# A change to a kernel

A Trainium2 kernel in raw Bass. Each change is traced through the code before it is run; then its result is given, and at the end why.

## The inputs

From the reference program:

~~~python
D_MODEL = 1024
BATCH = 1
SEQ = 256
DEPTH = 2
GRID_W = 64
CTX_LEN = 256
N_MIXERS = 2
N_ATT_LAYERS = (DEPTH + 1) // 2
N_MLSTM_LAYERS = DEPTH // 2
ATT_HEADS = 8
ATT_KV_HEADS = 2
ATT_GROUP = ATT_HEADS // ATT_KV_HEADS
ATT_HEAD_DIM = D_MODEL // ATT_HEADS
ROPE_PAIRS_PER_AXIS = ATT_HEAD_DIM // 4
ROPE_THETA = 10000.0
Q_BLOCK = 128
MLSTM_HEADS = 4
MLSTM_V_DIM = D_MODEL // MLSTM_HEADS
MLSTM_QK_DIM = MLSTM_V_DIM // 2
MLSTM_CONV_W = 3
MLSTM_CHUNK = 64
D_FF = 2816
N_MOD = 9
DEEPNORM_ALPHA = (2.0 * DEPTH) ** 0.25
DEEPNORM_BETA = (8.0 * DEPTH) ** -0.25
LN_EPS = 1e-5
RMS_EPS = 1e-6
CHUNK = 64
EPS = 1e-6
GN_EPS = 1e-5
RET_HEADS = 8
RET_DK = 64
RET_DV = 64
RET_W = RET_HEADS * RET_DV
ROPE_BASE = 10000.0
DSA_HEADS = 8
DSA_DH = 64
DSA_W = DSA_HEADS * DSA_DH
DSA_RQ = 256
DSA_RKV = 128
IDX_HEADS = 8
IDX_DIM = 32
TOPK_MAX = 256
MEM_LEN = 256
MEM_HEADS = 4
MEM_DH = 128
MEM_W = MEM_HEADS * MEM_DH
REL_BUCKETS = 32
REL_MAX_DIST = 128
D_FF_2 = 4 * D_MODEL
def setup_inputs(seed=0):
    out = dict(first_inputs(seed))
    for name, value in second_inputs(seed + 1).items():
        if name != "x":
            out[name + "_2"] = value
    return out
def setup_inputs(seed=0):
    import zlib
    import numpy as np
    out = dict(_drawn_inputs(seed))
    spreads = {}
    factors = {'ada_b': 2.786,
     'att_q_gain': 8.0,
     'att_k_gain': 8.0,
     'ml_conv_b': 8.0,
     'ml_norm_g': 7.874,
     'norm1_2': 3.007,
     'q_norm_2': 4.32,
     'kv_norm_2': 8.0,
     'mem_norm_2': 8.0,
     'norm2_2': 4.031,
     'final_norm_2': 5.664}
    for name, (base, spread) in spreads.items():
        noise = np.random.default_rng([zlib.crc32(name.encode()), seed]).standard_normal(out[name].shape)
        drawn = base * np.exp(spread * noise) if base else spread * noise
        out[name] = __import__('jax').numpy.asarray(drawn.astype(out[name].dtype))
    for name, factor in factors.items():
        out[name] = (out[name] * factor).astype(out[name].dtype)
    return out
~~~

## The kernel

This version passes the check below. Parts that the changes do not touch are left out, as marked.

~~~python
from contextlib import ExitStack
import numpy as np
import concourse.bass as bass
from concourse import mybir
F32 = mybir.dt.float32
F32R = mybir.dt.float32r
BF16 = mybir.dt.bfloat16
ALU = mybir.AluOpType
ACT = mybir.ActivationFunctionType
AX = mybir.AxisListType
P = 128
D = 1024
KD = D // P
# ... lines 14 to 29 left out
SPLIT = 4
UNIT = 2 * 512
# ... lines 32 to 66 left out
class Group:
    def __init__(self, index, units, unit0, done):
        self.index, self.half, self.units, self.unit0, self.done = index, index % 2, units, unit0, done
class Unit:
    def __init__(self, place, tile):
        self.place, self.tile = place, tile
def at(value, i=None, step=1):
    return value if i is None else i * step + value
def build(nc, stream_of, w_of, first_w, consts, late, small, decay, onehot, cond, xin, memin, scratch, out):
    ctx = ExitStack()
    with ctx:
# ... lines 78 to 86 left out
        w_hi = ctx.enter_context(nc.sbuf_tensor("w_hi", [P, SPLIT, UNIT], F32R))
        w_lo = ctx.enter_context(nc.sbuf_tensor("w_lo", [P, SPLIT, UNIT], F32R))
# ... lines 89 to 96 left out
        MOD = sb("mod", 288)
        COND = L[:, 0:2048].rearrange("p (c k) -> p c k", c=2)
        JUNK = L[:, 2048:2560].bitcast(BF16)
        psum = [ctx.enter_context(nc.psum_tensor(f"half{h}", [P, 4, 512], F32)) for h in range(2)]
# ... lines 101 to 106 left out
        def tiles(buf, a, n, t):
            return buf[:, a:a + n * t].rearrange("p (n t) -> p n t", n=n)
# ... lines 109 to 111 left out
        banks_free = [sem("banks_free0"), sem("banks_free1")]
# ... lines 113 to 116 left out
        first_in = [sem(f"first_in{n}") for n in range(4)]
# ... lines 118 to 125 left out
        units = []
        def mod_unit():
            layer, tile = divmod(count["tiles"], N_MOD * KD)
            stream.append((("ada_w", layer), None, [(P * tile, P)]))
            count["tiles"] += 1
            return count["tiles"] - 1
        def linear(weight, k_rows, cols, tiles_between=0):
            n = k_rows // 256
            g = Group(count["groups"], n, len(units), None)
            for u in range(n):
                stream.append((weight, u, cols))
                place = len(stream) - 1
                units.append(Unit(place, mod_unit() if u < tiles_between else None))
            count["groups"] += 1
            return g
        def small_group():
            count["small"] += 1
            g = Group(count["groups"], 0, None, count["small"])
            count["groups"] += 1
            return g
        def claim(pe, g, i=None):
            if g.index >= 2:
                pe.wait_ge(banks_free[g.half], at(g.index // 2, i))
        def complete(eng, g, i=None):
            if g.units:
                eng.wait_ge(unit_used, at(g.unit0 + g.units, i, 8))
            else:
                eng.wait_ge(small_done, g.done)
        def evacuated(eng, g):
            eng.wait_ge(banks_free[g.half], g.index // 2 + 1)
        def split_hi(act, n, i=None, per=(0, 0)):
            r, to = units[n].place, n % SPLIT
            act.wait_ge(unit_full[r % RING], at(16 * (r // RING + 1), i, 16 * per[1] // RING))
            if n >= SPLIT:
                act.wait_ge(unit_used, at(n - SPLIT + 1, i, per[0]))
            act.copy(w_hi[:, to, :], ring[:, r % RING, :]).then_inc(hi_ready, 1)
        def dot_tile(dve, place, tile, i=None, per=(0, 0), tile_step=0):
            for c in range(2):
                col = 2 * tile + c
                to = MOD[:, col:col + 1] if i is None else MOD[:, bass.ds(i * (2 * tile_step) + col, 1)]
                dve.drain()
                if c == 0:
# ... lines 168 to 179 stand in the diff
        def advance_hi(act, g, loop=None):
            for n in ahead(g):
                split_hi(act, n, *(loop or ())[0:2])
        def advance_lo(dve, g, loop=None):
            for n in ahead(g):
                split_lo(dve, n, *(loop or ()))
        def loop_steps(groups, passes):
            n0, step = groups[0].unit0, groups[0].units + groups[1].units
            places = units[n0 + step].place - units[n0].place
            first = [units[n0 + SPLIT + m] for m in range(step)]
            tiles = 0
            if first[0].tile is not None and passes > 1:
                tiles = units[n0 + SPLIT + step].tile - first[0].tile
            assert places % RING == 0 and step % SPLIT == 0
            for p in range(passes):
                for m, u in enumerate(first):
                    v = units[n0 + SPLIT + p * step + m]
                    assert v.place == u.place + p * places
                    assert v.tile == (None if u.tile is None else u.tile + p * tiles)
            return (step, places), tiles
        def use_units(pe, g, product, i=None, per=(0, 0), ready=None):
            claim(pe, g, i)
            for u in range(g.units):
                n = g.unit0 + u
                r = units[n].place
                pe.wait_ge(unit_free[r % RING], at(r // RING + 1, i, per[1] // RING))
                for kk in range(2):
                    k = 2 * u + kk
                    if ready and k % ready[2] == 0:
                        pe.wait_ge(sig(ready[0]).sem, ready[1] + k // ready[2] + 1)
                    part = slice(512 * kk, 512 * kk + 512)
                    ins = product(w_hi[:, n % SPLIT, part], w_lo[:, n % SPLIT, part], k, k == 0, k == 2 * g.units - 1)
                ins.then_inc(unit_used, 1)
        def three(to, wh, wl, xh, xl, first, last, **how):
            nc.tensor.matmul(to, wh, xh, start=first, stop=False, **how)
            nc.tensor.matmul(to, wh, xl, start=False, stop=False, **how)
            return nc.tensor.matmul(to, wl, xh, start=False, stop=last, **how)
        def into_tiles(g, xh, xl, t, banks=4):
            def product(wh, wl, k, first, last):
                for b in range(banks):
                    c = slice(b * P, (b + 1) * P)
                    ins = three(psum[g.half][:, b, 0:t], wh[:, c], wl[:, c], xh[:, k, :], xl[:, k, :], first, last)
                return ins
            return product
        def into_rows(g, xh, xl, tok_tiles):
            def product(wh, wl, k, first, last):
                for b in range(tok_tiles):
                    c = slice(b * P, (b + 1) * P)
                    ins = three(psum[g.half][:, b, :], xh[:, k, c], xl[:, k, c], wh, wl, first, last)
                return ins
            return product
        def mods(layer):
            return MOD[:, 144 * layer:144 * layer + 144].rearrange("p (n c) -> p n c", c=2)
        def finish_mods(dve, layer, n, kind):
            a = CONST_AT["ada_b"][0] + 144 * layer + 16 * n
            m, b = MOD[:, 144 * layer + 16 * n:144 * layer + 16 * n + 16], C[:, a:a + 16]
# ... lines 236 to 246 left out
        def modulate_hi(act, mod, shift, t, modded, before):
            h, xh, _ = view(t)
            act.wait_ge(sig("mods_ready").sem, modded)
            if before is None:
                act.wait_ge(x_in, 16)
            for k in range(KD):
                if before:
                    act.wait_ge(sig("normed").sem, before.normed - KD + k + 1)
                times, plus = operand_of(mod, shift, before)
# ... lines 256 to 258 left out
        def shift_and_scale(dve, layer, shift, norm_col=None):
            finish_mods(dve, layer, shift, "shift")
            finish_mods(dve, layer, shift + 1, "scale")
            if norm_col is not None:
                g, b = (C[:, CONST_AT[n][0] + norm_col:CONST_AT[n][0] + norm_col + KD] for n in ("ln_g", "ln_b"))
                scale, shift_ = mods(layer)[:, 8 * (shift + 1):8 * (shift + 2), :], mods(layer)[:, 8 * shift:8 * (shift + 1), :]
                for to, x in ((NORM_TIMES, g), (NORM_PLUS, b)):
                    dve.tensor_tensor(to, scale, x.rearrange("p (k o) -> p k o", o=1).broadcast_to([P, KD, 2]), ALU.mult)
                dve.tensor_scalar(RES_TIMES, g, ALPHA, None, ALU.mult)
                dve.tensor_scalar(RES_PLUS, b, ALPHA, None, ALU.mult)
                dve.drain()
                dve.tensor_tensor(NORM_PLUS, NORM_PLUS, shift_, ALU.add)
            dve.drain().then_inc(sig("mods_ready").sem, 1)
        NORM_TIMES, NORM_PLUS = (EX[:, a:a + 16].rearrange("p (k c) -> p k c", c=2) for a in (1024, 1040))
        RES_TIMES, RES_PLUS = EX[:, 1056:1064], EX[:, 1064:1072]
        def operand_of(mod, shift, before):
            if before:
                return NORM_TIMES, NORM_PLUS
            return mod[:, 8 * (shift + 1):8 * (shift + 2), :], mod[:, 8 * shift:8 * (shift + 1), :]
        def modulate_lo(dve, mod, shift, t, planned, before):
            h, xh, xl = view(t)
            if before is None:
                dve.wait_ge(x_in, 16)
            for k in range(KD + 1):
                if before and k < KD:
                    before.scale(dve, k)
                if k:
                    dve.drain()
                    dve.wait_ge(sig("operand_hi").sem, planned - KD + k)
                    split_lo_part(dve, xl[:, k - 1, :], EX[:, 512 * ((k - 1) % 2):512 * ((k - 1) % 2) + t],
                                  xh[:, k - 1, :]).then_inc(sig("operand_ready").sem, 1)
                if k < KD:
                    if before:
                        dve.drain()
                    times, plus = operand_of(mod, shift, before)
# ... lines 294 to 299 stand in the diff
                    dve.tensor_scalar(h[:, k, :], h[:, k, :], RES_TIMES[:, k:k + 1], RES_PLUS[:, k:k + 1], ALU.mult, ALU.add)
            else:
                dve.tensor_scalar(h, h, ALPHA, None, ALU.mult)
            dve.drain()
        def add_gated(dve, g, mod, gate, tile0, t, signal=None):
            h = view(t)[0]
            advance_lo(dve, g)
            complete(dve, g)
            for b in range(4):
                for n, at_ in segs(t):
                    k = tile0 + b
                    ins = dve.scalar_tensor_tensor(h[:, k, at_], psum[g.half][:, b, at_], mod[:, 8 * gate + k, n:n + 1],
                                                   h[:, k, at_], ALU.mult, ALU.add)
                if tile0:
                    ins.then_inc(sig("residual_ready").sem, 1)
            if tile0:
                dve.drain().then_inc(banks_free[g.half], 1)
            else:
                ins.then_inc(banks_free[g.half], 1)
        class LayerNorm:
            def __init__(s, layer, n, t, to=None, mods_after=None):
                s.t, s.to, s.col, s.mods_after = t, to, 24 * layer + 8 * n, mods_after
                s.mean, s.var = small_group(), small_group()
                s.residual = sig("residual_ready").plan(4)
                s.centered = sig("centered").plan(KD)
                s.squared = sig("squared").plan(KD)
                s.std = sig("std_ready").plan()
                s.normed = sig("normed").plan(KD)
                s.rstd = BIG[:, 0:t]
            def tensor(s, pe):
                h = view(s.t)[0]
                sq = tiles(SQ, 0, KD, 512)
                claim(pe, s.mean)
                for k in range(KD):
                    if k >= 4:
# ... lines 335 to 342 left out
            def vector(s, dve):
                h = view(s.t)[0]
                if s.mods_after:
                    shift_and_scale(dve, *s.mods_after, s.col)
# ... lines 347 to 357 left out
            def affine(s, dve, k):
                h = view(s.t)[0]
                a, b = CONST_AT["ln_g"][0] + s.col + k, CONST_AT["ln_b"][0] + s.col + k
# ... lines 361 to 366 left out
                    act.activation(sq[:, k, 0:s.t], h[:, k, :], ACT.Square).then_inc(sig("squared").sem, 1)
                complete(act, s.var)
                act.activation(s.rstd, psum[s.var.half][:, 0, 0:s.t], ACT.Sqrt, bias=eps5,
                               scale=1.0).then_inc(sig("std_ready").sem, 1)
                act.drain().then_inc(banks_free[s.var.half], 1)
        class HalfFfn:
            def __init__(s, layer, n, t, before, to=None, tiles_up=0, tiles_down=(0, 0), mods_after=None):
                s.layer, s.n, s.t, s.before = layer, n, t, before
                s.mod, s.shift = mods(layer), 6 * n
                s.modded = sig("mods_ready").plan()
                s.hi = sig("operand_hi").plan(KD)
                s.operand = sig("operand_ready").plan(KD)
                s.stage0 = sig("silu_ready").planned
                for name in ("silu_ready", "gated_ready", "hidden_hi"):
                    sig(name).plan(11)
                s.lo0 = sig("tmp_free").planned
                sig("tmp_free").plan(12)
                s.up = [linear(("ffn_w_in", layer, n), D, [(256 * g, 256), (D_FF + 256 * g, 256)], tiles_up) for g in range(11)]
                s.down = [linear(("ffn_w_out", layer, n), D_FF, [(512 * g, 512)], tiles_down[g]) for g in range(2)]
                s.norm = LayerNorm(layer, 2 * n, t, to, mods_after)
                s.hh, s.hl = tiles(BIGR, 0, KF, t), tiles(ARR, 0, KF, t)
                s.tmp = EX[:, 0:2 * t].rearrange("p (n t) -> p n t", n=2)
            def tensor(s, pe):
                _, xh, xl = view(s.t)
                per, _ = loop_steps(s.up, 5)
                def product(g):
                    return into_tiles(g, xh, xl, s.t)
                with pe.Fori(0, 5) as i:
                    for j, g in enumerate(s.up[0:2]):
                        use_units(pe, g, product(g), i, per, None if j else ("operand_ready", s.operand - KD, 1))
                use_units(pe, s.up[10], product(s.up[10]))
                for n, g in enumerate(s.down):
                    use_units(pe, g, into_tiles(g, s.hh, s.hl, s.t), ready=None if n else ("tmp_free", s.lo0 + 1, 2))
                s.norm.tensor(pe)
# ... lines 401 to 406 stand in the diff
                    act.wait_ge(sig("tmp_free").sem, at(s.lo0 + n + 1, i, 2))
                    act.activation(s.tmp, psum[g.half][:, 0:2, 0:s.t], ACT.Silu).then_inc(sig("silu_ready").sem, 1)
                    act.wait_ge(sig("gated_ready").sem, at(s.stage0 + n + 1, i, 2))
                    act.copy(s.hh[:, to, :], s.tmp).then_inc(sig("hidden_hi").sem, 1)
                with act.Fori(0, 5) as i:
                    for j, g in enumerate(s.up[0:2]):
                        silu(g, j, bass.ds(i * 4 + 2 * j, 2), i)
                silu(s.up[10], 10, slice(20, 22))
                for g in s.down:
                    advance_hi(act, g)
                s.norm.scalar(act)
# ... lines 418 to 423 stand in the diff
                    dve.tensor_tensor(s.tmp, s.tmp, psum[g.half][:, 2:4, 0:s.t], ALU.mult).then_inc(sig("gated_ready").sem, 1)
                    dve.drain().then_inc(banks_free[g.half], 1)
                    dve.wait_ge(sig("hidden_hi").sem, at(s.stage0 + n + 1, i, 2))
                    split_lo_part(dve, s.hl[:, to, :], s.tmp, s.hh[:, to, :]).then_inc(sig("tmp_free").sem, 1)
                dve.drain().then_inc(sig("tmp_free").sem, 1)
                with dve.Fori(0, 5) as i:
                    for j, g in enumerate(s.up[0:2]):
                        times_u(g, j, bass.ds(i * 4 + 2 * j, 2), i)
                times_u(s.up[10], 10, slice(20, 22))
                finish_mods(dve, s.layer, s.shift + 2, "half")
                for n, g in enumerate(s.down):
                    add_gated(dve, g, s.mod, s.shift + 2, 4 * n, s.t)
                s.norm.vector(dve)
        class Attention:
            def __init__(s, before):
                s.mod, s.before = mods(0), before
                s.modded = sig("mods_ready").plan()
                s.hi = sig("operand_hi").plan(KD)
                s.operand = sig("operand_ready").plan(KD)
                w = ("att_w_in", 0)
                s.proj, s.norms, s.rots = [], [], []
                s.proj.append(linear(w, D, [(0, 512)]))
                s.proj.append(linear(w, D, [(1024, 512)]))
                s.norms.append(small_group())
                s.rots.append(small_group())
                rel.plan_turn(0)
                s.norms.append(small_group())
                s.rots.append(small_group())
                s.spread = small_group()
                s.proj.append(linear(w, D, [(512, 512)]))
                s.sq_ready = sig("head_squares").plan(3)
                s.std = sig("head_std").plan(3)
                s.k_rstd = sig("key_rstd").plan()
                s.roped = sig("head_roped").plan(3)
# ... lines 458 to 472 left out
                s.outp = [linear(("att_w_out", 0), D, [(512 * g, 512)]) for g in range(2)]
# ... lines 474 to 492 left out
            def tensor(s, pe):
                _, xh, xl = view(512)
                g = s.proj[1]
                def kv(wh, wl, k, first, last):
                    into_tiles(g, xh, xl, 512, 2)(wh, wl, k, first, last)
                    for b in range(4):
                        c = slice(b * P, (b + 1) * P)
                        ins = three(psum[g.half][:, 2 + b // 2, 256 * (b % 2):256 * (b % 2) + 256], xh[:, k, c], xl[:, k, c],
                                    wh[:, 256:512], wl[:, 256:512], first and b % 2 == 0, last, skip_group_check=True)
                    return ins
                def norm(n):
# ... lines 504 to 507 left out
                    for b in range(nt):
                        for tt in range(4):
                            ins = pe.matmul(psum[g.half][:, 0, 4 * b + tt:4 * b + tt + 1], sq[:, b, tt * P:(tt + 1) * P],
                                            cst("mean_128")[:, 0:1], start=b == tt == 0, stop=True, skip_group_check=True)
# ... lines 512 to 529 left out
                for n in range(8):
                    b, tt = divmod(n, 4)
                    ins = pe.matmul(psum[s.spread.half][:, b, tt * P:(tt + 1) * P], s.k_times[:, n:n + 1].broadcast_to([P, P]), ident,
                                    start=tt == 0, stop=True, skip_group_check=True)
# ... lines 534 to 579 left out
            def scalar(s, act):
                modulate_hi(act, s.mod, 3, 512, s.modded, s.before)
# ... lines 582 to 604 left out
                for r in range(10):
# ... lines 606 to 619 left out
                    if 1 <= r < 9:
                        gt = s.turned[r - 1]
                        nb = s.round(r - 1)[1] // 128
                        complete(act, gt)
                        act.copy(s.PT[(r - 1) % 2][:, 0:2 * nb, :].rearrange("p (b a) t -> p b (a t)", b=nb),
                                 psum[gt.half][:, 0:nb, :]).then_inc(banks_free[gt.half], 1)
# ... lines 626 to 633 left out
            def vector(s, dve):
                modulate_lo(dve, s.mod, 3, 512, s.hi, s.before)
# ... lines 636 to 703 left out
        class Mlstm:
            def __init__(s, before):
                s.mod, s.before = mods(1), before
# ... lines 707 to 711 left out
                for first in (3072, 3076):
                    gate_cols += [(first, 4), (None, 28), (first + 8, 4), (None, 92)]
                s.gates = linear(w, D, gate_cols + [(None, 256)])
                s.q, s.k = linear(w, D, [(0, 512)]), linear(w, D, [(512, 512)])
                s.v = [linear(w, D, [(1024, 512)])]
                s.turned = small_group()
                s.v.append(linear(w, D, [(1536, 512)]))
                s.o = [linear(w, D, [(2048 + 512 * g, 512)]) for g in range(2)]
# ... lines 720 to 734 left out
                s.outp = [linear(("ml_w_out", 0), D, [(0, 512)])]
                s.vars.append(small_group())
                s.outp.append(linear(("ml_w_out", 0), D, [(512, 512)]))
# ... lines 738 to 764 left out
            def tensor(s, pe):
# ... lines 766 to 824 left out
                def product(wh, wl, k, first, last):
# ... lines 826 to 829 left out
                    return into_tiles(s.outp[0], s.OH, s.OL, SEG)(wh, wl, k, first, last)
# ... lines 831 to 834 left out
            def scalar(s, act):
                modulate_hi(act, s.mod, 3, 512, s.modded, s.before)
# ... lines 837 to 907 left out
            def vector(s, dve):
                i_row, f_row, g_row, m_row, floor, fabs, bsum, one = s.rows
                modulate_lo(dve, s.mod, 3, 512, s.hi, s.before)
# ... lines 911 to 934 left out
                def scan(to, src, op0, op1, first):
                    for r, c_, l_, end in ((slice(0, 4), con, lat, 511), (slice(32, 36), rcon, rlat, SEG)):
                        dve.tensor_tensor_scan(to[r, c_], one[r, con], src[r, c_], first, op0, op1)
# ... lines 938 to 1063 left out
        class Rms:
            def __init__(s, x, to, n, matrix, scale, gain, parts=None, first=0):
                s.squares = SQ2[:, first:first + n, :]
                s.x, s.to, s.n, s.matrix, s.scale, s.gain, s.parts = x, to, n, matrix, scale, gain, parts
                s.g = small_group()
                s.x_ready = sig("x2_ready").plan(KD) if x is X2 else None
# ... lines 1070 to 1114 left out
        class Branches:
            def __init__(s, layer, before=None):
                s.layer = layer
                w = ("w_in_2", layer)
                s.before = before
# ... lines 1120 to 1122 left out
                s.lat = linear(w, D, [(2048, 384)] + [(2432, 32)] * 4)
                s.rq = linear(w, D, [(0, 512)])
                s.qn = Rms(CQ, CQ, 2, "mean_128", 0.5, ("q_norm", 2 * layer), (s.cqh, s.cql))
                ckv = CKV.rearrange("p (o t) -> p o t", o=1)
                s.kvn = Rms(ckv, ckv, 1, "mean_128", 1.0, ("kv_norm", layer), first=4)
                s.rk = linear(w, D, [(512, 512)])
                s.uq = linear(("w_uq_2", layer), 256, [(0, 512)])
                s.iw = small_group()
                s.rv = linear(w, D, [(1024, 512)])
                s.qidx, s.ckvn = small_group(), small_group()
                s.rots = [small_group(), small_group()]
                s.rg = linear(w, D, [(1536, 512)])
                s.index = [small_group(), small_group()]
                s.mq = linear(w, D, [(2472, 512)])
                s.index += [small_group(), small_group()]
                s.gates, s.qlat, s.decays, s.rets = [], [], [], []
                for g in range(6):
                    s.gates.append(linear(w, D, [(2984 + 512 * g, 512)]))
# ... lines 1141 to 1148 left out
                s.mk = linear(("w_mem_kv_2", layer), D, [(0, 512)])
# ... lines 1150 to 1153 left out
                for r in range(8):
                    if r < 6:
                        s.scores.append(small_group())
                    if r == 0:
                        s.rvar = small_group()
                        s.mv = linear(("w_mem_kv_2", layer), D, [(512, 512)])
# ... lines 1160 to 1169 left out
                s.outp = [linear(("w_out_2", layer), D, [(512 * g, 512)]) for g in range(2)]
# ... lines 1171 to 1182 left out
                s.place = {"ret": 0, "dsa": 1, "mem": 2}
# ... lines 1184 to 1196 left out
            def tensor(s, pe):
# ... lines 1198 to 1267 left out
                def retention_read(p):
# ... lines 1269 to 1271 left out
                    for hh in range(2):
                        for j in range(2):
                            ins = pe.matmul(psum[g.half][:, hh, P * j:SEG], RV[:, j, p * P:(p + 1) * P],
                                            PB[:, 4 * (p % 2) + 2 * hh + j, P * j:SEG], start=j == 0, stop=j == 1, skip_group_check=True)
# ... lines 1276 to 1308 left out
                for r in range(8):
# ... lines 1310 to 1328 left out
                    if 1 <= r < 7:
# ... lines 1330 to 1334 left out
                        for it in range(4):
                            for j in range(2):
                                b, first = ((it // 2) * 2 + j, (it % 2) * P) if kind == "mem" else (it, j * P)
                                ins = pe.transpose(psum[gt.half][:, b, first:first + P], prob[:, it, j * P:(j + 1) * P], ident)
# ... lines 1339 to 1370 left out
            def scalar(s, act):
                def take(g, to, func=ACT.Copy):
                    if g.units:
# ... lines 1374 to 1472 left out
            def vector(s, dve):
                if s.before:
                    s.before.scale(dve, 0)
                    dve.drain()
                    for k in range(KD):
                        if k + 1 < KD:
                            s.before.scale(dve, k + 1)
                        s.before.affine(dve, k)
# ... lines 1481 to 1579 left out
                def merge(n, c):
# ... lines 1581 to 1584 left out
                    first = 8 * s.place[n] + 4 * c
                    gate = GS[:, first:first + 4, :]
# ... lines 1587 to 1647 left out
        class SquaredRelu:
            def __init__(s, layer):
# ... lines 1650 to 1655 left out
                s.up = [linear(("w_ff1_2", layer), D, [(512 * g, 512)]) for g in range(8)]
# ... lines 1657 to 1659 left out
            def tensor(s, pe):
                per, _ = loop_steps(s.up, 4)
                s.norm.tensor(pe)
                with pe.Fori(0, 4) as i:
                    for j, g in enumerate(s.up[0:2]):
                        use_units(pe, g, into_tiles(g, HNH, HNL, SEG), i, per, None if j else ("rms_ready", s.norm.ready - KD, 1))
                for n, g in enumerate(s.down):
                    use_units(pe, g, into_tiles(g, s.hh, s.hl, SEG), ready=None if n else ("ff_tmp_free", s.lo0 + 1, 4))
            def scalar(s, act):
                per, _ = loop_steps(s.up, 4)
                s.norm.scalar(act)
                with act.Fori(0, 4) as i:
                    for j, g in enumerate(s.up[0:2]):
                        advance_hi(act, g, (i, per))
# ... lines 1674 to 1680 left out
            def vector(s, dve):
                per, tile_step = loop_steps(s.up, 4)
                s.norm.vector(dve)
                dve.drain().then_inc(sig("ff_tmp_free").sem, 1)
                with dve.Fori(0, 4) as i:
                    for j, g in enumerate(s.up[0:2]):
                        to = bass.ds(i * 8 + 4 * j, 4)
                        advance_lo(dve, g, (i, per, tile_step))
# ... lines 1689 to 1703 left out
                s.turn = []
                s.at = (8192, 4096)
            def plan_turn(s, tt):
                s.turn.append(small_group())
            def tensor(s, pe):
                g = s.row
                claim(pe, g)
                pe.wait_ge(consts_in, 16)
                pe.wait_ge(onehot_in, 16)
                pe.matmul(psum[g.half][0:8, 0, :], cst("rel_bias", REL_BUCKETS), SQ[0:REL_BUCKETS, 0:512], start=True,
                          stop=True).then_inc(small_done, 1)
            def vector(s, dve):
                complete(dve, s.row)
                dve.tensor_copy(SQ[0:8, 512:1024], psum[s.row.half][0:8, 0, :]).then_inc(banks_free[s.row.half], 1)
            def tensor_turn(s, pe, tt):
                g = s.turn[tt]
                claim(pe, g)
                pe.wait_ge(flipped_in, 32)
                for b in range(4):
                    ins = pe.matmul(psum[g.half][:, b, :], flipm, AR[:, 4096 + 2048 * tt + 512 * b:4608 + 2048 * tt + 512 * b],
                                    start=True, stop=True)
                ins.then_inc(small_done, 1)
            def scalar_turn(s, act, tt):
                g = s.turn[tt]
                complete(act, g)
                act.copy(AR[:, s.at[tt]:s.at[tt] + 2048].rearrange("p (b t) -> p b t", b=4),
                         psum[g.half][:, :, :]).then_inc(banks_free[g.half], 1)
        class FirstMods:
            def __init__(s):
                count["tiles"] += 16
                s.g = small_group()
            def landing(s, n):
                return (BIG if n < 2 else AR)[:, 4096 * (n % 2):4096 * (n % 2) + 4096]
            def tensor(s, pe):
# ... lines 1738 to 1749 stand in the diff
                act.activation(cst("cvec"), cst("cvec"), ACT.Silu).then_inc(sig("cvec_ready").sem, 1)
            def vector(s, dve):
# ... lines 1752 to 1765 stand in the diff
        ffn00 = HalfFfn(0, 0, 512, None, tiles_up=4, tiles_down=(11, 11), mods_after=(0, 3))
        att = Attention(ffn00.norm)
        ffn01 = HalfFfn(0, 1, 512, att.norm, tiles_up=4, tiles_down=(11, 7), mods_after=(1, 0))
        assert count["tiles"] == 2 * N_MOD * KD
        ffn10 = HalfFfn(1, 0, 512, ffn01.norm, mods_after=(1, 3))
        mlstm = Mlstm(ffn10.norm)
        ffn11 = HalfFfn(1, 1, SEG, mlstm.norm, to=X2)
        br0, ff0 = Branches(0, ffn11.norm), SquaredRelu(0)
        br1, ff1 = Branches(1), SquaredRelu(1)
        final = Rms(X2, PB, KD, "mean_d", 1.0, ("final", 0))
        n_units = len(stream)
        weights = stream_of(n_units)
        w_of.extend(stream)
        block = ctx.enter_context(nc.Block())
        @block.sync
        def _(sp):
            sp.dma_start(C[:, :], consts).then_inc(consts_in, 16)
            sp.dma_start(SQ[0:REL_BUCKETS, 0:512], onehot).then_inc(onehot_in, 16)
            sp.dma_start(L[:, 0:2048], cond).then_inc(cond_in, 16)
            for n in range(4):
                sp.dma_start(first_mods.landing(n), first_w[n]).then_inc(first_in[n], 16)
            sp.dma_start(ring[:, 0, :], weights[0]).then_inc(unit_full[0], 16)
            sp.dma_start(H[:, :], xin).then_inc(x_in, 16)
            for j in range(1, RING):
                sp.dma_start(ring[:, j, :], weights[j]).then_inc(unit_full[j], 16)
            with sp.Fori(1, n_units // RING) as i:
                for j in range(RING):
                    sp.wait_ge(unit_free[j], i)
                    sp.dma_start(ring[:, j, :], weights[i * RING + j]).then_inc(unit_full[j], 16)
            for u in range(n_units - n_units % RING, n_units):
                sp.wait_ge(unit_free[u % RING], u // RING)
                sp.dma_start(ring[:, u % RING, :], weights[u]).then_inc(unit_full[u % RING], 16)
            sp.wait_ge(sig("rms_ready").sem, final.ready)
            sp.dma_start(out, H[:, 2048:4096]).then_inc(result_out, 16)
# ... lines 1800 to 1809 left out
            for tt, g in enumerate(rel.turn):
                evacuated(pool, g)
                pool.dma_start(scratch[1][:, 2048 * tt:2048 * tt + 2048], AR[:, rel.at[tt]:rel.at[tt] + 2048]).then_inc(row_out, 16)
            pool.wait_ge(row_out, 48)
            pool.wait_ge(sig("mods_ready").sem, ffn10.modded)
            pool.dma_start(L[:, :], late).then_inc(late_in, 16)
            for layer, br in enumerate((br0, br1)):
                if layer == 0:
                    evacuated(pool, ffn11.down[1])
                else:
                    evacuated(pool, ff0.down[1])
                pool.dma_start(SM, small[layer]).then_inc(small_in, 16)
                pool.dma_start(TAB, decay).then_inc(table_in, 16)
                complete(pool, br.qlat[1])
                pool.dma_start(SQ[:, 2048:4096], memin).then_inc(mem_in, 16)
                evacuated(pool, br.decays[3])
                pool.dma_start(TAB, scratch[1]).then_inc(table_in, 16)
        @block.tensor
        def _(pe):
            rel.tensor(pe)
            first_mods.tensor(pe)
            ffn00.tensor(pe)
            att.tensor(pe)
            ffn01.tensor(pe)
            ffn10.tensor(pe)
            mlstm.tensor(pe)
            ffn11.tensor(pe)
            br0.tensor(pe)
            ff0.tensor(pe)
            br1.tensor(pe)
            ff1.tensor(pe)
            final.tensor(pe)
        @block.scalar
        def _(act):
# ... lines 1844 to 1850 stand in the diff
            ffn01.scalar(act)
            ffn10.scalar(act)
            mlstm.scalar(act)
            ffn11.scalar(act)
            br0.scalar(act)
            ff0.scalar(act)
            br1.scalar(act)
            ff1.scalar(act)
            final.scalar(act)
        @block.vector
        def _(dve):
            dve.wait_ge(consts_in, 16)
# ... lines 1863 to 1870 stand in the diff
            dve.wait_ge(row_out, 48)
            ffn01.vector(dve)
            ffn10.vector(dve)
            mlstm.vector(dve)
            ffn11.vector(dve)
            br0.vector(dve)
            ff0.vector(dve)
            br1.vector(dve)
            ff1.vector(dve)
            final.vector(dve)
def shape_constants():
    f = np.float32
    c = {}
    c["ident"] = np.eye(P, dtype=f)
    c["flip"] = np.eye(P, dtype=f)[::-1]
    c["mean_d"] = np.full((P, P), 1.0 / D, f)
    c["ones"] = np.ones((P, P), f)
    c["mean_128"] = np.full((P, P), 1.0 / P, f)
    c["mean_256"] = np.full((P, P), 1.0 / 256, f)
    c["mean_64"] = np.kron(np.eye(2), np.full((64, 64), 1.0 / 64)).astype(f)
    rot = np.zeros((P, P), f)
    for m in range(P):
        rot[m + 32 if m % 64 < 32 else m - 32, m] = -1.0 if m % 64 < 32 else 1.0
    c["rot"] = rot
    t = np.arange(SEG)
    inv = (np.float32(10000.0) ** (-np.arange(32, dtype=f) / np.float32(32))).astype(f)
    p = np.arange(P)
    pos = np.where((p[:, None] // 64) == 0, (t // GRID_W)[None], (t % GRID_W)[None]).astype(f)
    ang = (pos * inv[p % 32][:, None]).astype(f).astype(np.float64)
    c["cos_att"], c["sin_att"] = np.cos(ang).astype(f), np.sin(ang).astype(f)
    ang = (t[None].astype(f) * inv[p % 32][:, None]).astype(f).astype(np.float64)
    c["cos_ret"], c["sin_ret"] = np.cos(ang).astype(f), np.sin(ang).astype(f)
    s = np.arange(SEG)
    fwd = (s[:, None] <= t[None]).astype(f).reshape(2, P, SEG)
    bwd = (s[:, None] >= t[None]).astype(f).reshape(2, P, SEG)
    c["causal"] = np.stack([fwd, bwd]).transpose(2, 0, 1, 3).reshape(P, -1)
    end = (t // CHUNK + 1) * CHUNK - 1
    adm = np.where(s[None] <= end[:, None], 0.0, NEG).astype(f).reshape(2, P, SEG)
    c["admit"] = adm.transpose(1, 0, 2).reshape(P, -1)
# ... lines 1910 to 1913 left out
    decay = dec.astype(f).reshape(8, 2, P, SEG).transpose(2, 0, 1, 3).reshape(P, -1)
# ... lines 1915 to 1921 left out
def feature_tiles(v):
    return np.ascontiguousarray(v.reshape(-1, P).T)
def token_tiles(x):
    return x.T.reshape(-1, P, x.shape[0]).transpose(1, 0, 2)
def kernel(**inp):
    import concourse.bacc as bacc
    from concourse.bass_utils import run_bass_kernel_spmd
    inp = {k: np.asarray(v) for k, v in inp.items()}
    c, decay, onehot = shape_constants()
    c["pad"] = np.zeros((P, 128), np.float32)
    c["ada_b"] = np.concatenate([np.repeat(feature_tiles(inp["ada_b"][l])[:, :, None], 2, 2).reshape(P, -1) for l in range(2)], 1)
    c["cvec"] = np.stack([feature_tiles(inp["c"]), feature_tiles(inp["c_ctx"])], 2)
    c["ln_g"], c["ln_b"] = feature_tiles(inp["ln_g"]), feature_tiles(inp["ln_b"])
    c["q_gain"], c["k_gain"] = inp["att_q_gain"].reshape(P, 1), inp["att_k_gain"].reshape(P, 1)
    gb = inp["ml_gate_b"].reshape(4, ML_HEADS)
    gate_b = np.zeros((P, 2), np.float32)
    for d in range(2):
        for n in range(2):
            gate_b[32 * d:32 * d + 4, n] = gb[2 * d + n]
    c["ml_gate_b"] = gate_b
    c["conv_w"] = inp["ml_conv_w"][0].reshape(3, 8, P).transpose(2, 1, 0)
    c["conv_b"] = feature_tiles(inp["ml_conv_b"])
    c["ml_norm"] = feature_tiles(inp["ml_norm_g"])
    for name, src in (("norm1", "norm1_2"), ("q_norm", "q_norm_2"), ("kv_norm", "kv_norm_2"), ("mem_norm", "mem_norm_2"),
                      ("norm2", "norm2_2"), ("final", "final_norm_2")):
        c[name] = feature_tiles(inp[src])
    rb = np.zeros((P, 8), np.float32)
    rb[0:REL_BUCKETS] = inp["rel_bias_2"]
    c["rel_bias"] = rb
    consts, late = (np.concatenate([np.asarray(c[n], np.float32).reshape(P, w) for n, w in names], 1) for names in (CONSTS, LATE))
    cond = np.concatenate([np.broadcast_to(inp["c"], (P, D)), np.broadcast_to(inp["c_ctx"][None], (P, D))], 1)
    smalls = np.zeros((2, P, SMALL_W), np.float32)
    for l in range(2):
        smalls[l, :, slice(*SMALL_AT["iq"])] = inp["w_iq_2"][l].reshape(2, P, 256).transpose(1, 0, 2).reshape(P, -1)
        smalls[l, :, slice(*SMALL_AT["uv"])] = inp["w_uv_2"][l].reshape(P, 512)
        smalls[l, :, slice(*SMALL_AT["ukT"])] = inp["w_uk_2"][l].reshape(P, 4, P).transpose(2, 1, 0).reshape(P, -1)
        smalls[l, :, slice(*SMALL_AT["iw"])] = inp["w_in_2"][l][:, 2464:2472].reshape(KD, P, 8).transpose(1, 0, 2).reshape(P, -1)
    nc = bacc.Bacc("TRN2", target_bir_lowering=False, num_devices=1)
    def dram(name, shape, kind):
        return nc.dram_tensor(name, shape, F32, kind=kind).ap()
# ... lines 1962 to 1968 stand in the diff
        "first_d": first,
        "x_d": np.concatenate([token_tiles(inp["x"][0]), token_tiles(inp["ctx"][0])], 2).reshape(P, -1),
        "mem_d": token_tiles(inp["mem_2"][0]).reshape(P, -1),
    }
    args = {k: dram(k, a.shape, "ExternalInput") for k, a in arrays.items()}
    build(nc, lambda n: dram("weights_d", (n, P, UNIT), "ExternalInput"), manifest, args["first_d"], args["consts_d"], args["late_d"], args["small_d"],
          args["decay_d"], args["onehot_d"], args["cond_d"], args["x_d"], args["mem_d"],
          (dram("bias_row_d", (8, 512), "Internal"), dram("bias_table_d", (P, 4096), "Internal")),
          dram("out_d", (P, KD * SEG), "ExternalOutput"))
    units = np.zeros((len(manifest), P, 2, 512), np.float32)
    for place, ((name, *index), u, cols) in enumerate(manifest):
        w = inp[name][tuple(index)]
        if u is None:
            units[place] = w[:, cols[0][0]:cols[0][0] + P].T.reshape(P, 2, 512)
            continue
        w = w[256 * u:256 * u + 256].reshape(2, P, -1).transpose(1, 0, 2)
        col = 0
        for first, width in cols:
            if first is not None:
                units[place, :, :, col:col + width] = w[:, :, first:first + width]
            col += width
    units = units.reshape(-1, P, UNIT)
    arrays["weights_d"] = units
    arrays = {k: np.ascontiguousarray(a) for k, a in arrays.items()}
    got = run_bass_kernel_spmd(nc, [arrays], core_ids=[0]).results[0]["out_d"]
    return np.ascontiguousarray(got.reshape(P, KD, SEG).transpose(2, 1, 0).reshape(1, SEG, D))
~~~

## The check

Each version is built for the chip and then run in the instruction-level simulator with its race detector on. The run must end, and the outputs must be finite and agree with the reference within bounds. A version can fail by a data race, a semaphore race, a deadlock, NaN or inf, wrong values, a read of memory that it has not written, or a refusal by the build. The simulator fills memory that was never written with NaN and refuses most reads of bytes that still belong to an earlier tile.

## Change 1, to the kernel above

~~~diff
--- before.py
+++ after.py
@@ -168,12 +168,12 @@
                     dve.wait_ge(unit_full[place % RING], at(16 * (place // RING + 1), i, 16 * per[1] // RING))
                 ins = dve.scalar_tensor_tensor(JUNK, ring[:, place % RING, :], 1.0, COND[:, c, :], ALU.mult, ALU.mult, accum_out=to)
             ins.then_inc(unit_free[place % RING], 1)
-        def split_lo(dve, n, i=None, per=(0, 0), tile_step=0):
+        def split_lo(dve, n, i=None, per=(0, 0), tile_step=0, with_tile=True):
             r, to = units[n].place, n % SPLIT
             dve.wait_ge(hi_ready, at(n + 1, i, per[0]))
             dve.tensor_tensor(w_lo[:, to, :], ring[:, r % RING, :], w_hi[:, to, :].bitcast(F32),
                               ALU.subtract).then_inc(unit_free[r % RING], 1)
-            if units[n].tile is not None:
+            if units[n].tile is not None and with_tile:
                 dot_tile(dve, r + 1, units[n].tile, i, per, tile_step)
         def ahead(g):
             return range(g.unit0 + SPLIT, min(g.unit0 + g.units + SPLIT, len(units)))
@@ -294,6 +294,8 @@
                     tmp = EX[:, 512 * (k % 2):512 * (k % 2) + t]
                     for n, at_ in segs(t):
                         dve.tensor_scalar(tmp[:, at_], h[:, k, at_], times[:, k, n:n + 1], plus[:, k, n:n + 1], ALU.mult, ALU.add)
+            if before is None:
+                split_lo(dve, 2, with_tile=False)
             dve.drain()
             if before:
                 for k in range(KD):
@@ -401,6 +403,9 @@
             def scalar(s, act):
                 per, _ = loop_steps(s.up, 5)
                 modulate_hi(act, s.mod, s.shift, s.t, s.modded, s.before)
+                if s.before is None:
+                    for n in (2, 3):
+                        split_hi(act, n)
                 def silu(g, n, to, i=None):
                     advance_hi(act, g, (i, per) if i is not None else None)
                     complete(act, g, i)
@@ -418,6 +423,11 @@
             def vector(s, dve):
                 per, tile_step = loop_steps(s.up, 5)
                 modulate_lo(dve, s.mod, s.shift, s.t, s.hi, s.before)
+                if s.before is None:
+                    for n in range(SPLIT):
+                        dot_tile(dve, units[n].place + 1, units[n].tile)
+                        if n == 0:
+                            split_lo(dve, 3, with_tile=False)
                 def times_u(g, n, to, i=None):
                     advance_lo(dve, g, (i, per, tile_step) if i is not None else None)
                     dve.wait_ge(sig("silu_ready").sem, at(s.stage0 + n + 1, i, 2))
@@ -1738,12 +1748,13 @@
                 x = cst("cvec").rearrange("p (k c) -> p k c", c=2)
                 claim(pe, s.g)
                 pe.wait_ge(sig("cvec_ready").sem, 1)
-                pe.wait_ge(first_in[1], 16)
-                w = tiles(s.landing(1), 0, KD, 512)
-                for k in range(KD):
-                    for b in range(4):
-                        ins = pe.matmul(psum[s.g.half][:, 0, 2 * b:2 * b + 2], w[:, k, b * P:b * P + P], x[:, k, :],
-                                        start=k == b == 0, stop=k == KD - 1, skip_group_check=True)
+                for n, nb, col in ((1, 4, 0), (3, 2, 8)):
+                    pe.wait_ge(first_in[n], 16)
+                    w = tiles(s.landing(n), 0, KD, nb * P)
+                    for k in range(KD):
+                        for b in range(nb):
+                            ins = pe.matmul(psum[s.g.half][:, 0, col + 2 * b:col + 2 * b + 2], w[:, k, b * P:b * P + P], x[:, k, :],
+                                            start=n == 1 and k == b == 0, stop=k == KD - 1, skip_group_check=True)
                 ins.then_inc(small_done, 1)
             def scalar(s, act):
                 act.wait_ge(consts_in, 16)
@@ -1752,14 +1763,15 @@
                 dve.wait_ge(sig("cond_ready").sem, 1)
                 for n in (0, 2, 3):
                     dve.wait_ge(first_in[n], 16)
-                    for b in range(4):
+                    for b in range(2 if n == 3 else 0, 4):
                         for c in range(2):
                             dve.drain()
                             col = 2 * (4 * n + b) + c
                             dve.scalar_tensor_tensor(JUNK, s.landing(n)[:, D * b:D * b + D], 1.0, COND[:, c, :], ALU.mult, ALU.mult,
                                                      accum_out=MOD[:, col:col + 1])
                 complete(dve, s.g)
-                dve.tensor_copy(MOD[:, 8:16], psum[s.g.half][:, 0, 0:8]).then_inc(banks_free[s.g.half], 1)
+                dve.tensor_copy(MOD[:, 8:16], psum[s.g.half][:, 0, 0:8])
+                dve.tensor_copy(MOD[:, 24:28], psum[s.g.half][:, 0, 8:12]).then_inc(banks_free[s.g.half], 1)
                 dve.drain()
         rel = RelBias()
         first_mods = FirstMods()
@@ -1844,7 +1856,7 @@
             first_mods.scalar(act)
             act.wait_ge(cond_in, 16)
             act.activation(L[:, 0:2048], L[:, 0:2048], ACT.Silu).then_inc(sig("cond_ready").sem, 1)
-            for n in range(SPLIT):
+            for n in range(2):
                 split_hi(act, n)
             ffn00.scalar(act)
             att.scalar(act)
@@ -1863,8 +1875,8 @@
             rel.vector(dve)
             first_mods.vector(dve)
             shift_and_scale(dve, 0, 0)
-            for n in range(SPLIT):
-                split_lo(dve, n)
+            for n in range(2):
+                split_lo(dve, n, with_tile=False)
             dve.wait_ge(row_out, 16)
             ffn00.vector(dve)
             att.vector(dve)
@@ -1962,7 +1974,9 @@
     first = np.zeros((4, P, 4096), np.float32)
     for n in range(4):
         w = inp["ada_w"][0][:, 512 * n:512 * n + 512]
-        first[n] = (w.reshape(KD, P, 512) if n == 1 else w.T.reshape(4, P, D)).transpose(1, 0, 2).reshape(P, -1)
+        on_pe = {1: 512, 3: 256}.get(n, 0)
+        first[n, :, 0:KD * on_pe] = w[:, 0:on_pe].reshape(KD, P, on_pe).transpose(1, 0, 2).reshape(P, -1)
+        first[n, :, KD * on_pe:] = w[:, on_pe:].T.reshape(-1, P, D).transpose(1, 0, 2).reshape(P, -1)
     manifest = []
     arrays = {
         "consts_d": consts, "late_d": late, "cond_d": cond, "small_d": smalls, "decay_d": decay, "onehot_d": onehot,
~~~

### Trace

1. Hunks in order.
   - `split_lo` gains `with_tile`, which gates `dot_tile`.
   - `modulate_lo`, when `before is None`, runs `split_lo(dve, 2, with_tile=False)` (w_lo slot 2, `hi_ready`, `unit_free`).
   - `HalfFfn.scalar` adds `split_hi` for 2 and 3.
   - `HalfFfn.vector` adds four `dot_tile` calls, with `split_lo(dve, 3)` after the first (MOD, JUNK, ring).
   - `FirstMods.tensor` adds landing 3 (AR) into PSUM columns 8..11.
   - `FirstMods.vector` drops b=0,1 of landing 3 and adds a copy to MOD[24:28].
   - The startup loops shrink from SPLIT=4 to 2 on both engines.
   - The host packing of `first` changes.

2. Who takes the new branches? Only `ffn00` is built with None. `att`, `ffn01`, `ffn10`, `mlstm` and `ffn11` pass a norm. `split_hi` therefore runs 0,1 at startup, then 2,3, then 4.. from `advance_hi`. `split_lo` runs 0,1, then 2, then 3, then 4... `hi_ready` reaches 1,2,3,4 in the order of the waits `n + 1`. Each unit is split exactly once, and tiles 16..19 are dotted exactly once.

3. Places: `ffn00.up[0]` has D/256 = 4 units and `tiles_up=4`, so units 0..3 sit at places 0,2,4,6 and their tiles at 1,3,5,7. RING is on a line left out. `loop_steps` asserts `places % RING == 0`. The SquaredRelu loop has 8 units and no tiles, hence 8 places, so RING divides 8.

4. Does moving the dots behind the splits starve the ring? With RING=8, all eight places are loaded before any reuse, so no wait forms.
   With RING=4, place 4 waits only for `unit_free[0] >= 1`, given by `split_lo(0)`. The SP queue then blocks on `unit_free[1] >= 1`, given by the dot of place 1, before it reaches place 6. `split_hi(2)` needs `unit_full[0] >= 32`, which is place 4 and is loaded. `split_lo(2)` needs `hi_ready >= 3` and proceeds. The dot of place 1 follows on DVE, SP loads place 5, and then place 6 because `split_lo(1)` freed slot 2. `split_hi(3)` passes at `unit_full[2] >= 32`, and `split_lo(3)`, placed after dot n=0, passes at `hi_ready >= 4`.
   The dot of place 3 frees slot 3, place 7 loads, and the dots of 5 and 7 find `unit_full` at 32. The cycle closes.
   A RING of 2 would put place 3's load, and so place 4's, behind a later dot; the hidden constant is not settled, and the position of `split_lo(3)` fits 4.

5. Does ScalarE reach `split_hi(2)`? `modulate_hi` waits on `mods_ready` and `x_in`, and with `before is None` on nothing produced inside `modulate_lo`. VectorE waits for `operand_hi` in the k loop, and `split_lo(2)` is after that loop. No mutual wait exists.

6. Can PE see an unfinished w_lo? `use_units` waits `unit_free[r % RING] >= r // RING + 1`. For RING=4, unit 2 waits slot 0 for 2, reached by `split_lo(0)` then `split_lo(2)`; unit 3 waits slot 2 for 2, reached by `split_lo(1)` then `split_lo(3)`. The tile slots 1 and 3 count only dots. Each count has a single meaning and VectorE is its only source.

7. First loop pass: `split_hi(4)` waits `unit_used >= 1` and place 8 in the ring, which needs slot 0 freed twice and places 5,6,7 loaded earlier on SP. All four dots precede `times_u` on VectorE, so these loads are released. The last pass uses the unchanged loop arithmetic from unit 4 on, with `unit_free` totals equal to the old ones.

8. Buffers near the moved work. Dots write JUNK and MOD columns 32..39, with `dve.drain()` before each. The Trainium skill's VectorE page says a same-engine read after write needs ordering. MOD 32..47 is first read in `finish_mods(dve, s.layer, s.shift + 2, "half")`, after the loop with its drains and waits. COND in L is overwritten only after `ffn10.modded`. EX is used by silu only after the retained `dve.drain().then_inc(sig("tmp_free").sem, 1)`. The in-place ALPHA scaling of `h` still follows all eight `operand_hi` waits, so ScalarE's reads of `h` are over.

9. PSUM flags. The first matmul, n=1, k=b=0, has start true; every other has false, including n=3. The PSUM page of the skill says one `first_mm` clears bits over the whole bank for the quadrants written, and a matmul without it overwrites where the bit is clear and then adds. M is 128, so all quadrants are covered. Columns 8..11 are overwritten at k=0 and added for k=1..7, and never cleared midway. `rel.row` is group 0 (half 0) and this group is index 1 (half 1), so VectorE's read of the row touches other banks.

10. Values. For n=3, `first[3]` columns 0..2047 hold w[:,0:256] as [P,8,256], matching `tiles(..., KD, 256)`. Columns 2048..4095 hold w[:,256:].T as two blocks of 1024, matching D*b for b=2,3. PE gives tiles 12,13, which are MOD columns 24..27, copied from 8..11 as 2b+c. The DVE dots give col 28,29 and 30,31. No column is missing or doubled. For n=1, 4096 columns hold [P,8,512] as before; for n=0,2, b=0..3 are unchanged.

11. Does the empty packing break on the host? n=0 gives shape (128,8,0) reshaped to (128,-1): known size 128, result (128,0). n=1 gives (0,1024) reshaped (-1,128,1024), then (128,0). Both are legal, since no known dimension is zero.

12. Is PE's new read of AR ordered? `pe.wait_ge(first_in[n], 16)` precedes it. Later VectorE writers follow `complete(dve, s.g)`, whose `small_done` increment sits on the last n=3 matmul. ScalarE operand writers wait for `mods_ready`, raised later by VectorE. The pool's load of flipped rows is partly left out; every printed consumer of it belongs to attention, and no printed line places it near startup.

13. Two copies drain the bank and only the second increments `banks_free`. Both are on VectorE, a strict FIFO queue by the skill, and only after `small_done`. The closing `dve.drain()` precedes `shift_and_scale`, so MOD 24..27 is landed before use.

14. Weighing: the riskiest new access is the wait of `split_lo(3)` on place 6 behind SP's wait for slot 1; the dot at n=0 placed directly before it closes that. The remaining doubt is the unseen RING and the unseen pool lines. The forecast is that this version runs to the end with matching values.

Verdict before the run: it passes the check (chance of passing: 88 in 100).

### Result

The version passed the check.

## Why change 1 passed

A near version deadlocked:

~~~text
DeadlockException: Deadlock detected!
simulate(): machine quiescent with 7 timeline(s) still parked — deadlock:
  Core 0: ACT waits for SP, SP waits for DVE, DVE waits for ACT.
  The program has branches, so an instruction said to be still to come may never run.
  Core 0: ACT is stuck at I-12423 (TensorCopy, kernel.py:161): unit_full2 (Sem102) is 16 and must be >= 32. SP I-92 (DMACopy, kernel.py:1805) would add 16, but comes 3 instructions after I-18879, where SP is stuck.
[cut]
~~~

From that version to this one:

~~~diff
--- before.py
+++ after.py
@@ -296,6 +296,5 @@
                         dve.tensor_scalar(tmp[:, at_], h[:, k, at_], times[:, k, n:n + 1], plus[:, k, n:n + 1], ALU.mult, ALU.add)
             if before is None:
-                for n in (2, 3):
-                    split_lo(dve, n, with_tile=False)
+                split_lo(dve, 2, with_tile=False)
             dve.drain()
             if before:
@@ -428,4 +427,6 @@
                     for n in range(SPLIT):
                         dot_tile(dve, units[n].place + 1, units[n].tile)
+                        if n == 0:
+                            split_lo(dve, 3, with_tile=False)
                 def times_u(g, n, to, i=None):
                     advance_lo(dve, g, (i, per, tile_step) if i is not None else None)
~~~

The easiest place to break is the startup order around the ring. The near version's message settles RING. ACT is stuck at a `TensorCopy` wanting `unit_full2` >= 32. Unit 3 has place 6, and 6 % 4 = 2 with 16 * (6 // 4 + 1) = 32, so RING is 4.

The rule comes from the code: SP issues its waits and loads in program order. It must pass `sp.wait_ge(unit_free[j], i)` for slot 1 before it loads place 6. Slot 1 is first freed by the dot of place 1.

In the near version `split_lo(dve, n, with_tile=False)` ran for 2 and 3 ahead of every dot. `split_lo(3)` waits for `hi_ready` >= 4, which `split_hi(3)` gives only once place 6 has landed. That closes ACT on SP, SP on DVE and DVE on ACT. The message puts the missing DMA 3 instructions after SP's stuck one. That matches the load of place 5, the wait for slot 2 and the load of place 6; slot 1 as SP's stuck wait is likely, since the printed part does not name it.

Here, of the splits of units 2 and 3, only `split_lo(dve, 2, with_tile=False)` precedes the dots, and it needs place 4, which `split_lo(0)` released. The dot for n == 0 frees slot 1. Slot 2 was already freed by `split_lo(1)`, so place 6 loads and `split_lo(dve, 3, with_tile=False)` passes.

The trace in hindsight. Step 4 decided it: it walked the RING=4 case and named the dot of place 1 as the release. The near version's message confirms that RING, which steps 3 and 4 had left open.

Step 6 is false beyond ffn00 in "The tile slots 1 and 3 count only dots". ffn00 takes 2 * (44 + 22) = 132 places. Attention's projections have no tiles, so place 133, in slot 1, is a weight unit freed by `split_lo`. The first four units are unaffected.

Step 9 rested on the left-out creation of `s.row`. Step 12 rested on left-out pool lines for the flipped rows, which `tensor_turn` reads from the AR columns that landing 3 uses. The simulator's race detector reported nothing there; a run on the chip is not run.

To carry over. When consumers of one in-order load ring are reordered, write out the place, slot and wait value of each load, and check that no consumer waits, even through another engine, for a load queued behind a slot that only its own later instruction frees.
